# A change to a kernel

A Trainium2 kernel in raw Bass. Each change is traced through the code before it is run; then its result is given, and at the end why.

## The inputs

From the reference program:

~~~python
D_MODEL = 1024
BATCH = 1
SEQ = 1024
DEPTH = 2
N_DIFF_HEADS = 4
DIFF_QK_DIM = 64
DIFF_V_DIM = 2 * DIFF_QK_DIM
ATTN_WIDTH = N_DIFF_HEADS * DIFF_V_DIM
Q_BLOCK = 128
SSD_HEAD_DIM = 64
SSD_WIDTH = D_MODEL // 2
SSD_HEADS = SSD_WIDTH // SSD_HEAD_DIM
SSD_GROUPS = 2
SSD_HEADS_PER_GROUP = SSD_HEADS // SSD_GROUPS
SSD_STATE = 64
SSD_CONV = 5
SSD_CHUNK = 128
SSD_CONV_CH = SSD_WIDTH + 2 * SSD_GROUPS * SSD_STATE
DT_MIN = 1e-3
DT_MAX = 1e-1
Q_COLS = N_DIFF_HEADS * 2 * DIFF_QK_DIM
K_COLS = Q_COLS
V_COLS = ATTN_WIDTH
Z_COLS = SSD_WIDTH
DT_COLS = 2 * SSD_HEADS
IN_COLS = Q_COLS + K_COLS + V_COLS + Z_COLS + SSD_CONV_CH + DT_COLS
SPLIT_POINTS = [Q_COLS, Q_COLS + K_COLS, Q_COLS + K_COLS + V_COLS,
                Q_COLS + K_COLS + V_COLS + Z_COLS,
                Q_COLS + K_COLS + V_COLS + Z_COLS + SSD_CONV_CH]
MIX_WIDTH = ATTN_WIDTH + SSD_WIDTH
FOURIER_GROUPS = 4
FOURIER_GROUP_DIM = D_MODEL // FOURIER_GROUPS
MOE_GROUPS = 4
MOE_TOP_K = 2
~~~

The reference program's inputs, by name, type and shape:

~~~text
x: float32 [1, 1024, 1024]
norm_mix: float32 [2, 1024]
norm_ffn: float32 [2, 1024]
w_in: float32 [1, 1024, 2832]
q_norm: float32 [1, 64]
k_norm: float32 [1, 64]
lambda_q1: float32 [1, 64]
lambda_k1: float32 [1, 64]
lambda_q2: float32 [1, 64]
lambda_k2: float32 [1, 64]
attn_subln: float32 [1, 128]
conv_w: float32 [1, 5, 768]
conv_b: float32 [1, 768]
dt_bias: float32 [1, 2, 8]
a_log: float32 [1, 2, 8]
d_skip: float32 [1, 8]
ssd_norm: float32 [1, 512]
w_out: float32 [1, 1024, 1024]
w_fourier: float32 [1, 1024, 1024]
router_group_w: float32 [2, 1024, 4]
router_group_b: float32 [2, 4]
router_expert_w: float32 [2, 1024, 4, 8]
router_expert_b: float32 [2, 4, 8]
expert_w1: float32 [2, 32, 1024, 256]
expert_w3: float32 [2, 32, 1024, 256]
expert_w2: float32 [2, 32, 256, 1024]
~~~

## The kernel

This version passes the check below. Parts that the changes do not touch are left out, as marked.

~~~python
from contextlib import ExitStack, contextmanager
# ... lines 2 to 7 stand in the diff
ACT = mybir.ActivationFunctionType
AX = mybir.AxisListType.X
P = 128
D = 1024
SEQ = 1024
T = SEQ // P
KT = D // P
# ... lines 15 to 24 left out
EXPERTS = 32
GROUPS = 4
PER_GROUP = EXPERTS // GROUPS
HID = 256
MAX_BLOCKS = 48
SLOT_BLOCKS = MAX_BLOCKS + 1
BIG = 1.0e30
# ... lines 32 to 37 stand in the diff
    if isinstance(value, int) and value <= 0:
        return
    eng.wait_ge(sem, value)
class Chain:
    def __init__(self, eng, sem):
        self.eng, self.sem, self.n = eng, sem, 0
    def __call__(self, ins):
        ins.then_inc(self.sem, 1)
        self.n = self.n + 1
        self.eng.wait_ge(self.sem, self.n)
def tt(e, out, a, b, op):
    return e.tensor_tensor(out=out, in0=a, in1=b, op=op)
def load_constants(nc, g):
# ... lines 51 to 70 stand in the diff
            @block.scalar
            def _(act):
# ... lines 73 to 79 left out
                act.dma_start(g.dtb[:, 0:16], io["dt_bias"][0].rearrange("a h -> (a h)").partition_broadcast(P)).then_inc(cst, 16)
                act.dma_start(g.dtb[:, 16:32], io["a_log"][0].rearrange("a h -> (a h)").partition_broadcast(P)).then_inc(cst, 16)
                act.dma_start(g.dskip[:], io["d_skip"][0].partition_broadcast(P)).then_inc(cst, 16)
                for n, name in enumerate(("lambda_q1", "lambda_k1", "lambda_q2", "lambda_k2")):
                    if n < 2:
                        act.dma_start(lam4[:, n, :], io[name][0].partition_broadcast(P)).then_inc(cst, 16)
# ... lines 86 to 89 left out
                act.wait_ge(cst, 16 * n_cst)
                nc.scalar.activation(g.dtb[:, 16:32], g.dtb[:, 16:32], ACT.Exp).then_inc(es, 1)
# ... lines 92 to 102 stand in the diff
                pe.wait_ge(cst, 16 * n_cst)
                nc.tensor.transpose(g.ps[:, 0, 0:N_ROWS], rows[0:N_ROWS, :], g.ident[0:N_ROWS, 0:N_ROWS]).then_inc(rt, 1)
            @block.vector
            def _(dve):
                step = Chain(dve, ds)
                dve.wait_ge(rowl, 16 * 10)
                dve.wait_ge(cst, 16 * n_cst)
                step(tt(nc.vector, lamp[:, 0, :], lam4[:, 0, :], lam4[:, 1, :], ALU.mult))
                step(tt(nc.vector, lamp[:, 1, :], lam4[:, 2, :], lam4[:, 3, :], ALU.mult))
                nc.vector.tensor_reduce(out=lams[:], in_=lamp[:], axis=AX, op=ALU.add).then_inc(ls, 1)
# ... lines 113 to 115 left out
                step(nc.vector.tensor_scalar(g.dtb[:, 16:32], g.dtb[:, 16:32], -1.0, None, ALU.mult))
                dve.wait_ge(rt, 1)
                step(nc.vector.tensor_copy(g.vecs[:, 0:N_ROWS], g.ps[:, 0, 0:N_ROWS]))
                for h in range(HEADS):
                    step(nc.vector.tensor_scalar(g.qscale[:, h:h + 1], g.vecs[:, ROW_QN:ROW_QN + 1],
                                                 QK ** -0.5 / SLOPES[h], None, ALU.mult))
# ... lines 122 to 128 stand in the diff
        gb, junk, ss, rs = sb("gain_b", [P, D]), sb("squares", [P, D]), sb("sumsq", [P, T]), sb("rstd", [P, T])
        gl, ssr, rsr = g.sem(f"gain_loaded_{tag}"), g.sem(f"sumsq_ready_{tag}"), g.sem(f"rstd_step_{tag}")
        hr, tr = g.sem(f"h_ready_{tag}"), g.sem(f"h_transposed_{tag}")
        ea, ed = g.sem(f"hT_low_ready_{tag}"), g.sem(f"hT_high_ready_{tag}")
        with nc.Block() as block:
# ... lines 134 to 139 stand in the diff
                    if first:
                        act.wait_ge(g.x_loaded, 16 * T)
# ... lines 142 to 145 left out
                for t in range(T):
# ... lines 147 to 149 left out
                    nc.scalar.activation(order(hT, t, 0), g.ps[:, 2 * (t % 2), :].rearrange("p (j n) -> p j n", n=P),
                                         ACT.Copy).then_inc(ea, 1)
            @block.gpsimd
            def _(pool):
                for t in range(T):
                    pool.wait_ge(ssr, t + 1)
                    nc.gpsimd.tensor_scalar(rs[:, t:t + 1], ss[:, t:t + 1], 1.0 / D, EPS, ALU.mult, ALU.add).then_inc(rsr, 1)
                    pool.wait_ge(rsr, 2 * t + 1)
                    tt(nc.gpsimd, rs[:, t:t + 1], rs[:, t:t + 1], g.mhalf[:, 0:1], ALU.pow).then_inc(rsr, 1)
            @block.vector
            def _(dve):
                dve.wait_ge(gl, 16)
                if first:
                    dve.wait_ge(g.x_loaded, 16 * T)
                def normed(t):
                    dve.wait_ge(rsr, 2 * t + 2)
                    if slots < T:
                        wait(dve, tr, t - slots + 1)
                    nc.vector.scalar_tensor_tensor(out=h[:, t % slots, :], in0=g.x[:, t, :], scalar=rs[:, t:t + 1], in1=gb[:],
                                                   op0=ALU.mult, op1=ALU.mult).then_inc(hr, 1)
                normed(0)
                for t in range(T):
# ... lines 172 to 174 left out
                    nc.vector.tensor_copy(order(hT, t, 1), g.ps[:, 2 * (t % 2) + 1, :].rearrange("p (j n) -> p j n", n=P)).then_inc(ed, 1)
            @block.tensor
            def _(pe):
                for t in range(T):
                    pe.wait_ge(hr, t + 1)
                    wait(pe, ea, t - 1)
                    wait(pe, ed, t - 1)
                    hv = h[:, t % slots, :]
                    for j in range(KT):
                        src = hv[:, j * P:(j + 1) * P] if blocked else hv.rearrange("p (q j) -> p j q", j=KT)[:, j, :]
                        last = nc.tensor.transpose(g.ps[:, 2 * (t % 2) + j // 4, (j % 4) * P:(j % 4 + 1) * P], src, g.ident[:])
                    last.then_inc(tr, 1)
# ... lines 187 to 189 left out
def order_tile(hT, t, half):
    return hT[:, 4 * half:4 * half + 4, t * P:(t + 1) * P]
def ssd_project(nc, g, hT, xbcT, xs, mixed, draw):
    io = g.io
    w_in = io["w_in"][0].rearrange("(p j) n -> p j n", j=KT)
    with ExitStack() as ctx:
        sb = lambda n, s: ctx.enter_context(nc.sbuf_tensor(n, s, F32))
        wx, wz, wd = sb("w_xbc", [P, KT, XBC]), sb("w_z", [P, KT, HALF]), sb("w_dt", [P, KT, 16])
        acc = sb("conv_acc", [P, 2, SEQ])
        wl, pr, ev = g.sem("w_xbc_loaded"), g.sem("ssd_unit_ready"), g.sem("ssd_unit_read")
        wzl, pads = g.sem("w_z_loaded"), g.sem("conv_pads_ready")
        cs, cv, sl, xt, xe = g.sem("conv_step"), g.sem("conv_ready"), g.sem("silu_ready"), g.sem("x_transposed"), g.sem("x_by_token_ready")
# ... lines 202 to 204 left out
            def _(sp):
                sp.dma_start(wx[:], w_in[:, :, COL_XBC:COL_XBC + XBC]).then_inc(wl, 16)
                sp.dma_start(wz[:], w_in[:, :, COL_Z:COL_Z + HALF]).then_inc(wzl, 16)
                sp.dma_start(wd[:], w_in[:, :, COL_DT:COL_DT + 16]).then_inc(wzl, 16)
            @block.gpsimd
            def _(pool):
                nc.gpsimd.memset(xbcT[:, :, 0:2], 0.0).then_inc(pads, 1)
                nc.gpsimd.memset(xbcT[:, :, SEQ + 2:SEQ + 4], 0.0).then_inc(pads, 1)
# ... lines 213 to 281 left out
def ssd_scan(nc, g, xbcT, xs, mixed, draw):
    NC = T
    with ExitStack() as ctx:
        sb = lambda n, s: ctx.enter_context(nc.sbuf_tensor(n, s, F32))
# ... lines 286 to 306 left out
        yg, sq, fin = g.sem("y_gated"), g.sem("ssd_squares_ready"), g.sem("ssd_rstd_step")
# ... lines 308 to 461 left out
def attention(nc, g, hT, mixed):
    io = g.io
    w_in = io["w_in"][0].rearrange("(p j) n -> p j n", j=KT)
    with ExitStack() as ctx:
        sb = lambda n, s: ctx.enter_context(nc.sbuf_tensor(n, s, F32))
# ... lines 467 to 470 left out
        dist = sb("negdist", [P, 1920])
# ... lines 472 to 478 left out
        dl, wl = g.sem("dist_loaded"), g.sem("w_qkv_loaded")
# ... lines 480 to 487 left out
        with nc.Block() as block:
            @block.sync
            def _(sp):
                sp.dma_start(dist[:], io["c_negdist"]).then_inc(dl, 16)
                def load(h):
                    for n in range(3):
                        sp.dma_start(w[:, :, n, :], w_in[:, :, bass.ds(h * P + n * HALF, P)]).then_inc(wl, 16)
                load(0)
                with sp.Fori(1, HEADS) as h:
                    sp.wait_ge(pj, h * T)
                    load(h)
# ... lines 499 to 606 left out
            def _(dve):
# ... lines 608 to 610 left out
                def head(h):
# ... lines 612 to 630 left out
                    for u in range(T):
                        for c in range(2):
# ... lines 633 to 636 left out
                            V.tensor_tensor_reduce(out=pr[:, u % 2, c, :], in0=g.ps[:, 2 * c:2 * c + 2, :].rearrange("p a n -> p (a n)"),
                                                   in1=dist[:, 896 - u * P:896 - u * P + SEQ], scale=nsl[:, 0:1], scalar=3.0e38,
                                                   op0=ALU.add, op1=ALU.min, accum_out=mx[:, u % 2, c:c + 1]).then_inc(ng, 1)
# ... lines 640 to 644 left out
                        V.scalar_tensor_tensor(out=cf[:, 1:2], in0=den[:, u, 0:1], scalar=g.neglam[:, 0:1], in1=cf[:, 1:2],
                                               op0=ALU.mult, op1=ALU.mult).then_inc(vs, 1)
# ... lines 647 to 649 left out
                        V.scalar_tensor_tensor(out=wt[:, u % 2, :], in0=pr[:, u % 2, 1, :], scalar=cf[:, 1:2], in1=pr[:, u % 2, 0, :],
                                               op0=ALU.mult, op1=ALU.add).then_inc(wr, 1)
                        dve.wait_ge(wr, h * T + u + 1)
                    dve.wait_ge(ofs, 2 * h + 2)
                    tt(V, mixed[:, :, bass.ds(h * VD, VD)], o[:], ors[:].unsqueeze(2).to_broadcast([P, T, VD]), ALU.mult).then_inc(fin, 1)
# ... lines 655 to 657 left out
def project_out(nc, g, tag, src, srcT, weight, scaled):
    with ExitStack() as ctx:
        w = ctx.enter_context(nc.sbuf_tensor(f"w_{tag}", [P, KT, D], F32))
        wl, tr = g.sem(f"w_loaded_{tag}"), g.sem(f"mix_transposed_{tag}")
# ... lines 662 to 664 left out
        with nc.Block() as block:
            @block.sync
            def _(sp):
                for j in range(KT):
                    sp.dma_start(w[:, j, :], wv[:, j, :]).then_inc(wl, 16)
            @block.tensor
            def _(pe):
# ... lines 672 to 680 left out
                pe.wait_ge(wl, 16 * KT)
# ... lines 682 to 690 left out
            def _(act):
                if src is not None:
                    for t in range(T):
                        act.wait_ge(tr, t + 1)
                        nc.scalar.activation(srcT[:, 0:4, t * P:(t + 1) * P], g.ps[:, 2 * (t % 2), :].rearrange("p (j n) -> p j n", n=P), ACT.Copy,
                                             scale=scaled[:, ROW_SUBLN:ROW_SUBLN + 1]).then_inc(ea, 1)
            @block.vector
            def _(dve):
                if src is not None:
                    for t in range(T):
                        dve.wait_ge(tr, t + 1)
                        for j in range(4):
                            nc.vector.tensor_scalar(srcT[:, 4 + j, t * P:(t + 1) * P], g.ps[:, 2 * (t % 2) + 1, j * P:(j + 1) * P],
                                                    scaled[:, ROW_SSDN + j:ROW_SSDN + j + 1], None, ALU.mult).then_inc(ed, 1)
# ... lines 705 to 711 stand in the diff
        sb = lambda n, s, d=F32: ctx.enter_context(nc.sbuf_tensor(f"{n}_r{layer}", s, d))
        rw, rb = sb("router_w", [P, KT, NL]), sb("router_b", [P, NL])
        gl, el = sb("group_logits", [P, T, 8]), sb("expert_logits", [P, T, EXPERTS])
# ... lines 715 to 717 left out
        m12 = sb("choice", [P, 2, T, EXPERTS])
        both, pre = sb("chosen", [P, T, EXPERTS]), sb("chosen_before", [P, T, EXPERTS])
        ge, gs, gp = sb("group_exp", [P, T, 4]), sb("group_sum", [P, T]), sb("group_p", [P, T])
        de, dn = sb("expert_exp", [P, T]), sb("expert_den", [P, T])
# ... lines 722 to 738 stand in the diff
                with nc.allow_non_contiguous_dma("router weights, rows of 4 and 32"):
                    sp.dma_start(rw[:, :, 0:GROUPS], rgw).then_inc(rl, 16)
                    sp.dma_start(rw[:, :, GROUPS:], rew).then_inc(rl, 16)
                    sp.dma_start(rb[:, 0:GROUPS], io["router_group_b"][layer].partition_broadcast(P)).then_inc(rl, 16)
                    sp.dma_start(rb[:, GROUPS:], io["router_expert_b"][layer].rearrange("g e -> (g e)").partition_broadcast(P)).then_inc(rl, 16)
            @block.tensor
            def _(pe):
                pe.wait_ge(rl, 64)
                for t in range(T):
                    for j in range(KT):
                        last = nc.tensor.matmul(g.ps[:, 0, t * NL:(t + 1) * NL], hT[:, j, t * P:(t + 1) * P], rw[:, j, :], start=j == 0, stop=j == KT - 1)
                last.then_inc(lr, 1)
                pe.wait_ge(ch, 1)
                for t in range(T):
# ... lines 753 to 758 stand in the diff
                nc.scalar.activation(ge[:], ge[:], ACT.Exp).then_inc(ge_r, 1)
                act.wait_ge(gd, 2)
                nc.scalar.activation(de[:], de[:], ACT.Exp).then_inc(ge_r, 1)
            @block.vector
            def _(dve):
# ... lines 764 to 776 left out
                tt(V, ge[:], gl[:, :, 0:GROUPS], gm[:, :, 0:1].to_broadcast([P, T, GROUPS]), ALU.subtract).then_inc(gd, 1)
# ... lines 778 to 784 left out
                tt(V, de[:], em[:, :, 1], em[:, :, 0], ALU.subtract).then_inc(gd, 1)
# ... lines 786 to 792 left out
                tt(V, cnt[:], pre[:, T - 1, :], both[:, T - 1, :], ALU.add).then_inc(ch, 1)
# ... lines 794 to 799 left out
                dve.wait_ge(rr, 1)
# ... lines 801 to 804 left out
                for s in (1, 2, 4, 8, 16):
                    step(V.tensor_copy(dst[:, 0:s], src[:, 0:s]))
                    step(tt(V, dst[:, s:], src[:, s:], src[:, 0:EXPERTS - s], ALU.add))
                    src, dst = dst, (inc2 if dst is inc else inc)
                end, start = src, dst
                step(tt(V, start[:], end[:], nb[:], ALU.subtract))
                step(V.tensor_scalar(start[:], start[:], float(P), None, ALU.mult))
                step(tt(V, rk[:], g.ps[:, 1, 0:T * EXPERTS].rearrange("p (t n) -> p t n", n=EXPERTS), cE(start[:]), ALU.add))
# ... lines 813 to 854 stand in the diff
            for i in range(2):
                step(i, 0)
                step(i, 1)
            with eng.Fori(2, PAIRS) as i:
                with eng.If(i <= m):
                    step(i, 0)
                    step(i, 1)
                with eng.Else():
                    eng.nop()
            if finish:
                finish(m)
# ... lines 866 to 901 stand in the diff
            @block.tensor
# ... lines 903 to 910 stand in the diff
                    last.then_inc(xt, 1)
                def transpose_hidden(k, s):
                    pe.wait_ge(hr, k + 1)
# ... lines 914 to 918 left out
                def down(k, s, turn):
                    pe.wait_ge(he, k + 1)
                    pe.wait_ge(w2l[s], 16 * (turn + 1))
                    wait(pe, yea, k)
                    wait(pe, yed, k)
                    for half in range(2):
# ... lines 925 to 939 stand in the diff
                        transpose_hidden(k - 1, 1 - s)
                    transpose_x(k + 1, 1 - s, i + s)
                    if not first:
                        down(k - 1, 1 - s, i - 1 + s)
                def finish(m):
                    transpose_hidden(2 * m + 1, 1)
                    down(2 * m + 1, 1, m)
# ... lines 947 to 976 stand in the diff
                    nc.vector.tensor_copy(hT[:].rearrange("p j n -> p (j n)"), g.ps[:, 4, 0:2 * P]).then_inc(he, 1)
                def copy_y(k, s, stored):
# ... lines 979 to 994 stand in the diff
                    copy_hidden(2 * m + 1)
                    copy_y(2 * m + 1, 1, 16 * m)
                pairs(dve, step, finish)
# ... lines 998 to 1019 stand in the diff
                        if k == 0:
                            step(ins)
                    ins.then_inc(ad, 1)
            @block.sync
            def _(sp):
                if last_layer:
                    for t in range(T):
                        sp.wait_ge(ad, t + 1)
                        base = t // 4 + 2 * P * (t % 4)
                        sp.dma_start(g.io["out"][0, base:base + 2 * P - 1:2, :], g.x[:, t, :]).then_inc(out, 16)
                    sp.wait_ge(out, 16 * T)
def fourier(nc, g, hT, fT):
    io = g.io
    with ExitStack() as ctx:
        sb = lambda n, s: ctx.enter_context(nc.sbuf_tensor(n, s, F32))
# ... lines 1035 to 1041 left out
        with nc.Block() as block:
            @block.sync
            def _(sp):
                sp.dma_start(dch[:], io["c_dft_channels"].rearrange("(a p) n -> p a n", p=P)).then_inc(cl, 16)
                for par in range(2):
                    for cs in range(2):
                        sp.dma_start(dsq[:, par, cs, :, :], io["c_dft_tokens"][par, cs].rearrange("(a p) n -> p a n", p=P)).then_inc(sl, 16)
# ... lines 1049 to 1070 left out
            def _(act):
                for u in range(0, T * 4, 2):
                    t, gr = u // 4, u % 4
                    act.wait_ge(p1, u + 1)
                    nc.scalar.activation(ab[:, t, :, gr * 256:(gr + 1) * 256], g.ps[:, u % 4, :].rearrange("p (a n) -> p a n", a=2), ACT.Copy).then_inc(r1[0], 1)
                for c in range(KT):
                    act.wait_ge(p2, c + 1)
                    wait(act, fr, 2 * (c - 1))
                    nc.scalar.activation(ev[:, c % 2, :], g.ps[:, 4 + 2 * (c % 2), :], ACT.Copy).then_inc(er, 1)
            @block.vector
            def _(dve):
                for u in range(1, T * 4, 2):
                    t, gr = u // 4, u % 4
                    dve.wait_ge(p1, u + 1)
                    nc.vector.tensor_copy(ab[:, t, :, gr * 256:(gr + 1) * 256], g.ps[:, u % 4, :].rearrange("p (a n) -> p a n", a=2)).then_inc(r1[1], 1)
                for c in range(KT):
                    dve.wait_ge(er, c + 1)
                    for n, op in enumerate((ALU.add, ALU.subtract)):
                        tt(nc.vector, fT[:, c, n * HALF:(n + 1) * HALF], ev[:, c % 2, :], g.ps[:, 5 + 2 * (c % 2), :], op).then_inc(fr, 1)
# ... lines 1090 to 1093 left out
    before = nc.snapshot_sems()
# ... lines 1095 to 1097 left out
def build(nc, io):
    with ExitStack() as ctx:
        g = Shared()
# ... lines 1101 to 1116 stand in the diff
            sc = lambda n, s: c0.enter_context(nc.sbuf_tensor(n, s, F32))
            hT, mixed = sc("hT_mix0", [P, KT, SEQ]), sc("mixed", [P, T, D])
            with nc.sbuf_tensor("h_mix0", [P, 2, D], F32) as h:
                with stage(nc):
                    norm_transpose(nc, g, "mix0", io["norm_mix"][0], hT, h, order_natural, False, first=True)
# ... lines 1122 to 1132 left out
        for layer in range(2):
            if layer == 1:
                with nc.sbuf_tensor("hT_mix1", [P, KT, SEQ], F32) as hT:
                    with nc.sbuf_tensor("h_mix1", [P, 2, D], F32) as h:
                        with stage(nc):
                            norm_transpose(nc, g, "mix1", io["norm_mix"][1], hT, h, order_tile, True)
                    with stage(nc):
                        fourier(nc, g, hT, hT)
                    with stage(nc):
# ... lines 1142 to 1150 stand in the diff
                combine(nc, g, layer, layer == 1)
_INS = ['x', 'norm_mix', 'norm_ffn', 'w_in', 'q_norm', 'k_norm', 'lambda_q1', 'lambda_k1', 'lambda_q2', 'lambda_k2',
        'attn_subln', 'conv_w', 'conv_b', 'dt_bias', 'a_log', 'd_skip', 'ssd_norm', 'w_out', 'w_fourier',
        'router_group_w', 'router_group_b', 'router_expert_w', 'router_expert_b', 'expert_w1', 'expert_w3', 'expert_w2']
def shape_constants():
# ... lines 1156 to 1163 stand in the diff
    tokens = []
# ... lines 1165 to 1171 stand in the diff
    import concourse.bacc as _bacc
    from concourse.bass_utils import run_bass_kernel_spmd as _run
    nc = _bacc.Bacc("TRN2", target_bir_lowering=False, num_devices=1)
    arrays, io = {}, {}
# ... lines 1176 to 1178 left out
        io[name] = nc.dram_tensor(f"in_{name}", a.shape, F32, kind="ExternalInput").ap()
# ... lines 1180 to 1183 left out
~~~

## The check

Each version is built for the chip and then run in the instruction-level simulator with its race detector on. The run must end, and the outputs must be finite and agree with the reference within bounds. A version can fail by a data race, a semaphore race, a deadlock, NaN or inf, wrong values, a read of memory that it has not written, or a refusal by the build. The simulator fills memory that was never written with NaN and refuses most reads of bytes that still belong to an earlier tile.

## Change 1, to the kernel above

~~~diff
--- before.py
+++ after.py
@@ -2,6 +2,7 @@
 import concourse.bass as bass
 from concourse import mybir
 F32 = mybir.dt.float32
+F32R = mybir.dt.float32r
 I32 = mybir.dt.int32
 U32 = mybir.dt.uint32
 ALU = mybir.AluOpType
@@ -32,6 +33,7 @@
 EPS = 1e-6
 SLOPES = [2.0 ** (-8.0 * (h + 1) / HEADS) for h in range(HEADS)]
 LAMBDA_INIT = 0.8 - 0.6
+EMPTY = 1 << 20
 ROW_CONVW, ROW_CONVB, ROW_SSDN, ROW_SUBLN, ROW_QN, ROW_KN, N_ROWS = 0, 30, 36, 40, 41, 42, 43
 M_LE, M_GT, M_GE, M_LT, M_ONE = range(5)
 def wait(eng, sem, value):
@@ -51,20 +53,20 @@
     io = g.io
     with ExitStack() as ctx:
         rows = ctx.enter_context(nc.sbuf_tensor("rows", [P, P], F32))
-        zero = ctx.enter_context(nc.sbuf_tensor("zero", [P, D], F32))
         lam4 = ctx.enter_context(nc.sbuf_tensor("lam4", [P, 4, QK], F32))
         lamp = ctx.enter_context(nc.sbuf_tensor("lamp", [P, 2, QK], F32))
         lams = ctx.enter_context(nc.sbuf_tensor("lams", [P, 2], F32))
         cst, rowl = g.sem("constants_loaded"), g.sem("vector_rows_loaded")
-        zs, rt = g.sem("zero_ready"), g.sem("rows_transposed")
+        zs, rt = g.sem("minus_half_ready"), g.sem("rows_transposed")
         ds, ls, es = g.sem("dve_const_step"), g.sem("lambda_sums_ready"), g.sem("lambda_exps_ready")
-        n_cst = 8
+        n_cst = 9
         with nc.Block() as block:
             @block.sync
             def _(sp):
                 sp.dma_start(g.ident[:], io["c_ident"]).then_inc(cst, 16)
                 sp.dma_start(g.masks[:], io["c_masks"]).then_inc(cst, 16)
                 sp.dma_start(g.small[:], io["c_small"].partition_broadcast(P)).then_inc(cst, 16)
+                sp.dma_start(g.ids[:], io["c_ids"]).then_inc(cst, 16)
                 for t in range(T):
                     base = t // 4 + 2 * P * (t % 4)
                     sp.dma_start(g.x[:, t, :], io["x"][0, base:base + 2 * P - 1:2, :]).then_inc(g.x_loaded, 16)
@@ -92,11 +94,7 @@
             @block.gpsimd
             def _(pool):
                 nc.gpsimd.memset(g.mhalf[:], -0.5).then_inc(zs, 1)
-                nc.gpsimd.memset(zero[:], 0.0).then_inc(zs, 1)
-                pool.wait_ge(zs, 2)
-                for b in range(SLOT_BLOCKS):
-                    pool.dma_start(g.slots[b * P:(b + 1) * P, :], zero[:]).then_inc(g.slots_cleared, 16)
-                pool.wait_ge(g.slots_cleared, 16 * SLOT_BLOCKS)
+                pool.wait_ge(zs, 1)
             @block.tensor
             def _(pe):
                 pe.wait_ge(rowl, 16 * 10)
@@ -122,7 +120,7 @@
                     step(nc.vector.memset(g.negslope[:, h:h + 1], -SLOPES[h]))
                 step(nc.vector.tensor_scalar(g.vecs[:, ROW_SUBLN:ROW_SUBLN + 1], g.vecs[:, ROW_SUBLN:ROW_SUBLN + 1],
                                              1.0 - LAMBDA_INIT, None, ALU.mult))
-def norm_transpose(nc, g, tag, gain, hT, h, order, blocked, first=False):
+def norm_transpose(nc, g, tag, gain, hT, h, order, blocked, first=False, stored=None):
     slots = h.shape[1]
     with ExitStack() as ctx:
         sb = lambda n, s: ctx.enter_context(nc.sbuf_tensor(f"{n}_{tag}", s, F32))
@@ -134,6 +132,10 @@
             @block.sync
             def _(sp):
                 sp.dma_start(gb[:], gain.partition_broadcast(P)).then_inc(gl, 16)
+                if stored is not None:
+                    for t in range(T):
+                        sp.wait_ge(hr, t + 1)
+                        sp.dma_start(g.h_rows[t * P:(t + 1) * P, :], h[:, t, :]).then_inc(stored, 16)
             @block.scalar
             def _(act):
                 def squares(t):
@@ -705,7 +707,7 @@
                 for t in range(T):
                     dve.wait_ge(pr, t + 1)
                     tt(nc.vector, g.x[:, t, :], g.x[:, t, :], g.ps[:, 4 + 2 * (t % 2):6 + 2 * (t % 2), :].rearrange("p a n -> p (a n)"), ALU.add).then_inc(xa, 1)
-def route(nc, g, layer, hT, h):
+def route(nc, g, layer, hT):
     io = g.io
     NL = GROUPS + EXPERTS
     with ExitStack() as ctx:
@@ -722,17 +724,19 @@
         cnt, cge = sb("counts", [P, EXPERTS]), sb("count_steps", [P, EXPERTS, 8])
         nb, inc, inc2 = sb("n_blocks", [P, EXPERTS]), sb("blocks_end", [P, EXPERTS]), sb("blocks_end2", [P, EXPERTS])
         rk, rt = sb("slot_of", [P, T, EXPERTS]), sb("slot_tmp", [P, T, EXPERTS])
-        df = sb("slot_f", [P, 2, T])
+        df, si, sf = sb("slot_f", [P, 2, T]), sb("slot_parts", [P, 2, 2 * T], I32), sb("slot_parts_f", [P, 2, 2 * T])
+        hq, hb = sb("onehot_place", [P, 2 * T, P]), sb("onehot_block", [P, 2 * T, SLOT_BLOCKS])
+        pad, tab = sb("slot_empty", [P, SLOT_BLOCKS]), sb("slot_choice", [P, SLOT_BLOCKS])
         bt, bf = sb("block_cmp", [1, MAX_BLOCKS, EXPERTS]), sb("block_expert_f", [1, MAX_BLOCKS])
         npf = sb("n_pairs_f", [1, 2])
         cmp24 = sb("pair_cmp", [1, MAX_BLOCKS // 2])
         rl, lr = g.sem(f"router_loaded_{layer}"), g.sem(f"logits_ready_{layer}")
         vs, gd, ge_r = g.sem(f"dve_route_step_{layer}"), g.sem(f"softmax_in_{layer}"), g.sem(f"softmax_exp_{layer}")
-        ch, rr, sd = g.sem(f"chosen_ready_{layer}"), g.sem(f"ranks_ready_{layer}"), g.sem(f"slots_ready_{layer}")
-        sc = g.sem(f"scattered_{layer}")
+        ch, rr = g.sem(f"chosen_ready_{layer}"), g.sem(f"ranks_ready_{layer}")
+        ohr, tbr = g.sem(f"onehots_ready_{layer}"), g.sem(f"slot_choices_ready_{layer}")
         rgw = io["router_group_w"][layer].rearrange("(p j) g -> p j g", j=KT)
         rew = io["router_expert_w"][layer].rearrange("(p j) g e -> p j (g e)", j=KT)
-        iota_e, grp_e, iota_b, j128 = (g.small[:, a:b] for a, b in ((0, 32), (32, 64), (64, 112), (112, 120)))
+        iota_e, grp_e, j128, iota_b, iota_p = (g.small[:, a:b] for a, b in ((0, 32), (32, 64), (64, 72), (72, 121), (121, 249)))
         with nc.Block() as block:
             @block.sync
             def _(sp):
@@ -753,6 +757,10 @@
                     nc.tensor.matmul(g.ps[:, 1, t * EXPERTS:(t + 1) * EXPERTS], g.masks[:, M_LT * P:(M_LT + 1) * P], both[:, t, :], start=True, stop=False)
                     nc.tensor.matmul(g.ps[:, 1, t * EXPERTS:(t + 1) * EXPERTS], g.masks[:, M_ONE * P:(M_ONE + 1) * P], pre[:, t, :], start=False, stop=True)
                 nc.tensor.matmul(g.ps[:, 2, 0:EXPERTS], g.masks[:, M_ONE * P:(M_ONE + 1) * P], cnt[:], start=True, stop=True).then_inc(rr, 1)
+                pe.wait_ge(ohr, 1)
+                for m in range(2 * T):
+                    last = nc.tensor.matmul(g.ps[:, 3, 0:SLOT_BLOCKS], hq[:, m, :], hb[:, m, :], start=m == 0, stop=m == 2 * T - 1)
+                last.then_inc(tbr, 1)
             @block.scalar
             def _(act):
                 act.wait_ge(gd, 1)
@@ -813,42 +821,51 @@
                 for k in range(2):
                     step(tt(V, rt[:], rk[:], m12[:, k], ALU.mult))
                     step(V.tensor_reduce(out=df[:, k, :], in_=rt[:], axis=AX, op=ALU.add))
-                V.tensor_copy(g.slot_i[:], df[:]).then_inc(sd, 1)
+                M = 2 * T
+                step(V.tensor_copy(si[:, 0, :], df[:].rearrange("p k t -> p (k t)")))
+                step(V.tensor_scalar(si[:, 1, :], si[:, 0, :], P - 1, None, ALU.bitwise_and))
+                step(V.tensor_scalar(si[:, 0, :], si[:, 0, :], P.bit_length() - 1, None, ALU.arith_shift_right))
+                step(V.tensor_copy(sf[:], si[:]))
+                step(tt(V, hq[:], iota_p.unsqueeze(1).to_broadcast([P, M, P]), sf[:, 1, :].unsqueeze(2).to_broadcast([P, M, P]), ALU.is_equal))
+                step(tt(V, hb[:], iota_b.unsqueeze(1).to_broadcast([P, M, SLOT_BLOCKS]), sf[:, 0, :].unsqueeze(2).to_broadcast([P, M, SLOT_BLOCKS]), ALU.is_equal))
+                tt(V, hb[:], hb[:], g.ids[:].unsqueeze(2).to_broadcast([P, M, SLOT_BLOCKS]), ALU.mult).then_inc(ohr, 1)
                 step(tt(V, bt[:], end[0:1, :].unsqueeze(1).to_broadcast([1, MAX_BLOCKS, EXPERTS]),
-                        iota_b[0:1, :].unsqueeze(2).to_broadcast([1, MAX_BLOCKS, EXPERTS]), ALU.is_le))
+                        iota_b[0:1, 0:MAX_BLOCKS].unsqueeze(2).to_broadcast([1, MAX_BLOCKS, EXPERTS]), ALU.is_le))
                 step(V.tensor_reduce(out=bf[:], in_=bt[:], axis=AX, op=ALU.add))
                 step(V.tensor_scalar(bf[:], bf[:], float(EXPERTS - 1), None, ALU.min))
                 step(V.tensor_copy(g.block_expert[:], bf[:]))
                 step(tt(V, cmp24[:], end[0:1, EXPERTS - 1:EXPERTS].to_broadcast([1, MAX_BLOCKS // 2]), iota_b[0:1, 0:MAX_BLOCKS:2], ALU.is_gt))
                 step(V.tensor_reduce(out=npf[:, 0:1], in_=cmp24[:], axis=AX, op=ALU.add))
                 step(V.tensor_scalar(g.last_pair[:], npf[:, 0:1], -1.0, None, ALU.add))
-            @block.gpsimd
-            def _(pool):
-                pool.wait_ge(sd, 1)
-                for t in range(T):
-                    for k in range(2):
-                        pool.indirect_dma_start(out=g.slots[:, :], out_offset=bass.IndirectOffsetOnAxis(ap=g.slot_i[:, k, t:t + 1], axis=0),
-                                                in_=h[:, t, :], in_offset=None).then_inc(sc, 16)
-                pool.wait_ge(sc, 16 * 2 * T)
+                dve.wait_ge(tbr, 1)
+                step(V.tensor_scalar(pad[:], g.ps[:, 3, 0:SLOT_BLOCKS], 0.0, float(EMPTY), ALU.is_equal, ALU.mult))
+                step(V.scalar_tensor_tensor(out=tab[:], in0=g.ps[:, 3, 0:SLOT_BLOCKS], scalar=-1.0, in1=pad[:], op0=ALU.add, op1=ALU.add))
+                step(V.tensor_copy(g.slot_y[:], tab[:]))
+                step(V.tensor_scalar(g.slot_x[:], g.slot_y[:], 1, None, ALU.arith_shift_right))
 def experts(nc, g, layer):
     io = g.io
     w1 = io["expert_w1"][layer].rearrange("e (p j) n -> e p j n", j=KT)
     w3 = io["expert_w3"][layer].rearrange("e (p j) n -> e p j n", j=KT)
     w2 = io["expert_w2"][layer].rearrange("e (p j) n -> e p (j n)", j=2)
     with ExitStack() as ctx:
-        sb = lambda n, s: ctx.enter_context(nc.sbuf_tensor(f"{n}_e{layer}", s, F32))
-        w13, w2s = sb("w13", [P, 2, 2, KT, HID]), sb("w2", [P, 2, 2, D])
-        xb, xT = sb("x_block", [P, 2, D]), sb("xT_block", [P, 2, KT, P])
+        sb = lambda n, s, d=F32: ctx.enter_context(nc.sbuf_tensor(f"{n}_e{layer}", s, d))
+        raw, w2s = sb("w13_raw", [P, 2, 2, KT, HID]), sb("w2", [P, 2, 2, D])
+        wh, wl = sb("w13_hi", [P, 2, 2, KT, HID], F32R), sb("w13_lo", [P, 2, 2, KT, HID], F32R)
+        xb = sb("x_block", [P, 2, D])
+        xh, xlo = sb("xT_hi", [P, 2, KT, P], F32R), sb("xT_lo", [P, 2, KT, P], F32R)
         sg, hid, hT = sb("silu", [P, 2, HID]), sb("hidden", [P, 2, HID]), sb("hiddenT", [P, 2, P])
         yb = sb("y_block", [P, 2, D])
+        ix, iy = sb("gather_rows", [P, 2], I32), sb("scatter_rows", [P, 2], I32)
         xl = [g.sem(f"x_block_loaded{s}_{layer}") for s in range(2)]
-        w13l = [g.sem(f"w13_loaded{s}_{layer}") for s in range(2)]
+        w13l = [[g.sem(f"w{n}_loaded{s}_{layer}") for n in (1, 3)] for s in range(2)]
         w2l = [g.sem(f"w2_loaded{s}_{layer}") for s in range(2)]
         yst = [g.sem(f"y_stored{s}_{layer}") for s in range(2)]
-        xt, xea, xed = g.sem(f"xT_ready_{layer}"), g.sem(f"xT_low_read_{layer}"), g.sem(f"xT_high_read_{layer}")
+        xt, xhr, xlr = g.sem(f"x_transposed_{layer}"), g.sem(f"xT_hi_ready_{layer}"), g.sem(f"xT_lo_ready_{layer}")
+        whr, wlr = g.sem(f"w13_hi_ready_{layer}"), g.sem(f"w13_lo_ready_{layer}")
         gu, sil, hr = g.sem(f"gate_up_ready_{layer}"), g.sem(f"silu_done_{layer}"), g.sem(f"hidden_ready_{layer}")
         ht, he, yr = g.sem(f"hidden_transposed_{layer}"), g.sem(f"hiddenT_ready_{layer}"), g.sem(f"y_ready_{layer}")
         yea, yed = g.sem(f"y_low_read_{layer}"), g.sem(f"y_high_read_{layer}")
+        ixr, iyr, x0 = g.sem(f"gather_rows_ready_{layer}"), g.sem(f"scatter_rows_ready_{layer}"), g.sem(f"x_block_cleared_{layer}")
         PAIRS = MAX_BLOCKS // 2
         def pairs(eng, step, finish=None):
             m = eng.value_load(g.last_pair[0:1, 0:1], min_val=0, max_val=PAIRS - 1)
@@ -866,36 +883,46 @@
         with nc.Block() as block:
             @block.sync
             def _(sp):
-                def load_x(k, s):
-                    sp.dma_start(xb[:, s, :], g.slots[bass.ds(k * P, P), :]).then_inc(xl[s], 16)
-                load_x(0, 0)
                 def step(i, s):
                     k = 2 * i + s
-                    wait(sp, xt, k)
-                    load_x(k + 1, 1 - s)
                     e = sp.value_load(g.block_expert[0:1, bass.ds(k, 1)], min_val=0, max_val=EXPERTS - 1)
-                    wait(sp, gu, k - 1)
                     for n, w in enumerate((w1, w3)):
-                        sp.dma_start(w13[:, s, n, :, :], w[bass.ds(e, 1), :, :, :].rearrange("e p j n -> (e p) j n")).then_inc(w13l[s], 16)
+                        wait(sp, wlr, 2 * (k - 2) + n + 1)
+                        sp.dma_start(raw[:, s, n, :, :], w[bass.ds(e, 1), :, :, :].rearrange("e p j n -> (e p) j n")).then_inc(w13l[s][n], 16)
+                    wait(sp, yr, k - 1)
+                    sp.dma_start(w2s[:, s, :, :].rearrange("p j n -> p (j n)"),
+                                 w2[bass.ds(e, 1), :, :].rearrange("e p n -> (e p) n")).then_inc(w2l[s], 16)
                 pairs(sp, step)
             @block.gpsimd
             def _(pool):
-                def store_y(i, s):
-                    k = 2 * i + s
+                def gather_x(k, s, turn):
+                    wait(pool, xl[s], 16 * turn)
+                    nc.gpsimd.tensor_copy(ix[:, s:s + 1], g.slot_x[:, bass.ds(k, 1)]).then_inc(ixr, 1)
+                    wait(pool, xt, k - 1)
+                    pool.wait_ge(ixr, k + 1)
+                    pool.indirect_dma_start(out=xb[:, s, :], out_offset=None, in_=g.h_rows[:, :],
+                                            in_offset=bass.IndirectOffsetOnAxis(ap=ix[:, s:s + 1], axis=0),
+                                            bounds_check=SEQ - 1, oob_is_err=False).then_inc(xl[s], 16)
+                def scatter_y(k, s, turn):
+                    wait(pool, yst[s], 16 * turn)
+                    nc.gpsimd.tensor_copy(iy[:, s:s + 1], g.slot_y[:, bass.ds(k, 1)]).then_inc(iyr, 1)
                     pool.wait_ge(yea, k + 1)
                     pool.wait_ge(yed, k + 1)
-                    pool.dma_start(g.slots[bass.ds(k * P, P), :], yb[:, s, :]).then_inc(yst[s], 16)
+                    pool.wait_ge(iyr, k + 1)
+                    pool.indirect_dma_start(out=g.y_rows[:, :], out_offset=bass.IndirectOffsetOnAxis(ap=iy[:, s:s + 1], axis=0),
+                                            in_=yb[:, s, :], in_offset=None,
+                                            bounds_check=2 * SEQ - 1, oob_is_err=False).then_inc(yst[s], 16)
+                nc.gpsimd.memset(xb[:], 0.0).then_inc(x0, 1)
+                pool.wait_ge(x0, 1)
+                pool.wait_ge(g.h_stored[layer], 16 * T)
+                gather_x(0, 0, 0)
                 def step(i, s):
                     k = 2 * i + s
-                    e = pool.value_load(g.block_expert[0:1, bass.ds(k, 1)], min_val=0, max_val=EXPERTS - 1)
-                    wait(pool, yr, k - 1)
-                    pool.dma_start(w2s[:, s, :, :].rearrange("p j n -> p (j n)"),
-                                   w2[bass.ds(e, 1), :, :].rearrange("e p n -> (e p) n")).then_inc(w2l[s], 16)
-                    if isinstance(k, int) and k == 0:
-                        return
-                    store_y(i - 1 + s, 1 - s)
+                    gather_x(k + 1, 1 - s, i + s)
+                    if not (isinstance(k, int) and k == 0):
+                        scatter_y(k - 1, 1 - s, i - 1 + s)
                 def finish(m):
-                    store_y(m, 1)
+                    scatter_y(2 * m + 1, 1, m)
                     for s in range(2):
                         pool.wait_ge(yst[s], 16 * (m + 1))
                 pairs(pool, step, finish)
@@ -903,8 +930,8 @@
             def _(pe):
                 def transpose_x(k, s, turn):
                     pe.wait_ge(xl[s], 16 * (turn + 1))
-                    wait(pe, xea, k)
-                    wait(pe, xed, k)
+                    wait(pe, xhr, 2 * k)
+                    wait(pe, xlr, 2 * k)
                     xv = xb[:, s, :].rearrange("p (q j) -> p j q", j=KT)
                     for j in range(KT):
                         last = nc.tensor.transpose(g.ps[:, 2 + j // 4, (j % 4) * P:(j % 4 + 1) * P], xv[:, j, :], g.ident[:])
@@ -925,15 +952,18 @@
                         for j in range(2):
                             last = nc.tensor.matmul(g.ps[:, 5 + half, :], hT[:, j, :], w2s[:, s, j, half * HALF:(half + 1) * HALF], start=j == 0, stop=j == 1)
                     last.then_inc(yr, 1)
+                pe.wait_ge(x0, 1)
                 transpose_x(0, 0, 0)
                 def step(i, s):
                     k = 2 * i + s
-                    pe.wait_ge(w13l[s], 32 * (i + 1))
-                    pe.wait_ge(xea, k + 1)
-                    pe.wait_ge(xed, k + 1)
+                    pe.wait_ge(whr, 2 * k + 2)
+                    pe.wait_ge(wlr, 2 * k + 2)
+                    pe.wait_ge(xhr, 2 * k + 2)
+                    pe.wait_ge(xlr, 2 * k + 2)
                     wait(pe, hr, k - 1)
                     for j in range(KT):
-                        last = nc.tensor.matmul(g.ps[:, s, :], xT[:, s, j, :], w13[:, s, :, j, :], start=j == 0, stop=j == KT - 1)
+                        for n, (a, b) in enumerate(((xh, wh), (xh, wl), (xlo, wh))):
+                            last = nc.tensor.matmul(g.ps[:, s, :], a[:, s, j, :], b[:, s, :, j, :], start=j == 0 and n == 0, stop=j == KT - 1 and n == 2)
                     last.then_inc(gu, 1)
                     first = isinstance(k, int) and k == 0
                     if not first:
@@ -947,30 +977,44 @@
                 pairs(pe, step, finish)
             @block.scalar
             def _(act):
-                def copy_x(k, s):
+                def split_w(k, s, turn):
+                    wait(act, gu, k - 1)
+                    for n in range(2):
+                        act.wait_ge(w13l[s][n], 16 * (turn + 1))
+                        nc.scalar.activation(wh[:, s, n, :, :], raw[:, s, n, :, :], ACT.Copy).then_inc(whr, 1)
+                def split_x(k, s):
                     act.wait_ge(xt, k + 1)
                     wait(act, gu, k - 1)
-                    nc.scalar.activation(xT[:, s, 0:4, :].rearrange("p j n -> p (j n)"), g.ps[:, 2, :], ACT.Copy).then_inc(xea, 1)
+                    for b in range(2):
+                        nc.scalar.activation(xh[:, s, 4 * b:4 * b + 4, :].rearrange("p j n -> p (j n)"), g.ps[:, 2 + b, :], ACT.Copy).then_inc(xhr, 1)
                 def copy_y(k, s, stored):
                     act.wait_ge(yr, k + 1)
                     wait(act, yst[s], stored)
                     nc.scalar.activation(yb[:, s, 0:HALF], g.ps[:, 5, :], ACT.Copy).then_inc(yea, 1)
-                copy_x(0, 0)
+                split_w(0, 0, 0)
+                split_x(0, 0)
                 def step(i, s):
                     k = 2 * i + s
+                    if s == 0:
+                        split_w(k + 1, 1, i)
                     act.wait_ge(gu, k + 1)
                     wait(act, hr, k - 1)
                     nc.scalar.activation(sg[:, s, :], g.ps[:, s, 0:HID], ACT.Silu).then_inc(sil, 1)
-                    copy_x(k + 1, 1 - s)
+                    split_x(k + 1, 1 - s)
                     if not (isinstance(k, int) and k == 0):
                         copy_y(k - 1, 1 - s, 16 * (i - 1 + s))
                 pairs(act, step, lambda m: copy_y(2 * m + 1, 1, 16 * m))
             @block.vector
             def _(dve):
-                def copy_x(k, s):
-                    dve.wait_ge(xt, k + 1)
-                    wait(dve, gu, k - 1)
-                    nc.vector.tensor_copy(xT[:, s, 4:8, :].rearrange("p j n -> p (j n)"), g.ps[:, 3, :]).then_inc(xed, 1)
+                def split_w(k, s):
+                    for n in range(2):
+                        dve.wait_ge(whr, 2 * k + n + 1)
+                        tt(nc.vector, wl[:, s, n, :, :], raw[:, s, n, :, :], wh[:, s, n, :, :].bitcast(F32), ALU.subtract).then_inc(wlr, 1)
+                def split_x(k, s):
+                    for b in range(2):
+                        dve.wait_ge(xhr, 2 * k + b + 1)
+                        tt(nc.vector, xlo[:, s, 4 * b:4 * b + 4, :].rearrange("p j n -> p (j n)"), g.ps[:, 2 + b, :],
+                           xh[:, s, 4 * b:4 * b + 4, :].rearrange("p j n -> p (j n)").bitcast(F32), ALU.subtract).then_inc(xlr, 1)
                 def copy_hidden(k):
                     dve.wait_ge(ht, k + 1)
                     wait(dve, yr, k)
@@ -979,16 +1023,18 @@
                     dve.wait_ge(yr, k + 1)
                     wait(dve, yst[s], stored)
                     nc.vector.tensor_copy(yb[:, s, HALF:], g.ps[:, 6, :]).then_inc(yed, 1)
-                copy_x(0, 0)
+                split_w(0, 0)
+                split_x(0, 0)
                 def step(i, s):
                     k = 2 * i + s
                     first = isinstance(k, int) and k == 0
                     if not first:
                         copy_hidden(k - 1)
+                    split_w(k + 1, 1 - s)
                     dve.wait_ge(sil, k + 1)
                     wait(dve, ht, k - 1)
                     tt(nc.vector, hid[:, s, :], sg[:, s, :], g.ps[:, s, HID:], ALU.mult).then_inc(hr, 1)
-                    copy_x(k + 1, 1 - s)
+                    split_x(k + 1, 1 - s)
                     if not first:
                         copy_y(k - 1, 1 - s, 16 * (i - 1 + s))
                 def finish(m):
@@ -998,22 +1044,21 @@
 def combine(nc, g, layer, last_layer):
     BUF = 4
     with ExitStack() as ctx:
-        yg = ctx.enter_context(nc.sbuf_tensor(f"y_gathered_{layer}", [P, BUF, 2, D], F32))
-        gt = [g.sem(f"y_gathered{s}_{layer}") for s in range(BUF)]
+        yg = ctx.enter_context(nc.sbuf_tensor(f"y_by_token_{layer}", [P, BUF, 2, D], F32))
+        gt = [g.sem(f"y_by_token_loaded{s}_{layer}") for s in range(BUF)]
         vs, ad, out = g.sem(f"dve_combine_step_{layer}"), g.sem(f"combined_{layer}"), g.sem(f"out_stored_{layer}")
+        yv = g.y_rows.rearrange("(t p k) n -> t p k n", p=P, k=2)
         with nc.Block() as block:
-            @block.gpsimd
-            def _(pool):
-                for t in range(T):
-                    wait(pool, ad, t - BUF + 1)
-                    for k in range(2):
-                        pool.indirect_dma_start(out=yg[:, t % BUF, k, :], out_offset=None, in_=g.slots[:, :],
-                                                in_offset=bass.IndirectOffsetOnAxis(ap=g.slot_i[:, k, t:t + 1], axis=0)).then_inc(gt[t % BUF], 16)
+            @block.scalar
+            def _(act):
+                for t in range(T):
+                    wait(act, ad, t - BUF + 1)
+                    act.dma_start(yg[:, t % BUF, :, :], yv[t]).then_inc(gt[t % BUF], 16)
             @block.vector
             def _(dve):
                 step = Chain(dve, vs)
                 for t in range(T):
-                    dve.wait_ge(gt[t % BUF], 32 * (t // BUF + 1))
+                    dve.wait_ge(gt[t % BUF], 16 * (t // BUF + 1))
                     for k in range(2):
                         ins = nc.vector.scalar_tensor_tensor(out=g.x[:, t, :], in0=yg[:, t % BUF, k, :], scalar=g.gates[:, k, t:t + 1], in1=g.x[:, t, :],
                                                              op0=ALU.mult, op1=ALU.add)
@@ -1101,16 +1146,19 @@
         g.io = io
         g.sem = lambda name: nc.alloc_semaphore(name=name)
         sb = lambda n, s, d=F32: ctx.enter_context(nc.sbuf_tensor(n, s, d))
-        g.slots = nc.dram_tensor("slots", (SLOT_BLOCKS * P, D), F32, kind="Internal").ap()
+        g.h_rows = nc.dram_tensor("h_rows", (SEQ, D), F32, kind="Internal").ap()
+        g.y_rows = nc.dram_tensor("y_rows", (2 * SEQ, D), F32, kind="Internal").ap()
         g.ps = ctx.enter_context(nc.psum_tensor("ps", [P, 8, HALF], F32))
         g.x = sb("x_sb", [P, T, D])
-        g.ident, g.masks, g.small = sb("ident", [P, P]), sb("masks", [P, 5 * P + 2]), sb("small", [P, 120])
+        g.ident, g.masks, g.small = sb("ident", [P, P]), sb("masks", [P, 5 * P + 2]), sb("small", [P, 249])
+        g.ids = sb("choice_ids", [P, 2 * T])
         g.vecs, g.dtb, g.dskip = sb("vecs", [P, 44]), sb("dt_bias_a", [P, 32]), sb("dskip", [P, 8])
         g.neglam, g.qscale, g.negslope = sb("neg_lambda", [P, 1]), sb("qscale", [P, HEADS]), sb("neg_slopes", [P, HEADS])
         g.mhalf = sb("minus_half", [P, T])
-        g.gates, g.slot_i = sb("gates", [P, 2, T]), sb("slot_i", [P, 2, T], I32)
+        g.gates = sb("gates", [P, 2, T])
+        g.slot_y, g.slot_x = sb("slot_y", [P, SLOT_BLOCKS], I32), sb("slot_x", [P, SLOT_BLOCKS], I32)
         g.block_expert, g.last_pair = sb("block_expert", [1, MAX_BLOCKS], I32), sb("last_pair", [1, 1], I32)
-        g.x_loaded, g.slots_cleared = g.sem("x_loaded"), g.sem("slots_cleared")
+        g.x_loaded, g.h_stored = g.sem("x_loaded"), [g.sem(f"h_stored_{n}") for n in range(2)]
         with stage(nc):
             load_constants(nc, g)
         with ExitStack() as c0:
@@ -1142,9 +1190,9 @@
                         project_out(nc, g, "out1", None, hT, io["w_fourier"][0], None)
             with nc.sbuf_tensor(f"hT_ffn{layer}", [P, KT, SEQ], F32) as hT, nc.sbuf_tensor(f"h_ffn{layer}", [P, T, D], F32) as h:
                 with stage(nc):
-                    norm_transpose(nc, g, f"ffn{layer}", io["norm_ffn"][layer], hT, h, order_tile, False)
+                    norm_transpose(nc, g, f"ffn{layer}", io["norm_ffn"][layer], hT, h, order_tile, False, stored=g.h_stored[layer])
                 with stage(nc):
-                    route(nc, g, layer, hT, h)
+                    route(nc, g, layer, hT)
             with stage(nc):
                 experts(nc, g, layer)
             with stage(nc):
@@ -1156,8 +1204,10 @@
     import numpy as np
     k, n = np.arange(P)[:, None], np.arange(P)[None, :]
     masks = np.concatenate([k <= n, k > n, k >= n, k < n, np.ones((P, P), bool), k < 64, k >= 64], axis=1).astype(np.float32)
-    small = np.concatenate([np.arange(32), np.arange(32) // PER_GROUP, np.arange(MAX_BLOCKS), np.arange(8) * P]).astype(np.float32)
+    small = np.concatenate([np.arange(32), np.arange(32) // PER_GROUP, np.arange(8) * P, np.arange(SLOT_BLOCKS), np.arange(P)]).astype(np.float32)
     negdist = -np.abs(k + 896 - np.arange(1920)[None, :]).astype(np.float32)
+    ids = (2 * (k[:, :, None] + P * np.arange(T)[None, None, :]) + np.arange(2)[None, :, None] + 1).astype(np.float32)
+    ids = ids.reshape(P, 2 * T)
     d = np.arange(256)
     ang = 2 * np.pi * ((d[:, None] * d[None, :]) % 256) / 256
     channels = (np.concatenate([np.cos(ang), np.sin(ang)], axis=1) / 512.0).astype(np.float32)
@@ -1165,7 +1215,7 @@
     for par in range(2):
         ang = 2 * np.pi * (((2 * np.arange(512) + par)[:, None] * np.arange(512)[None, :]) % 1024) / 1024
         tokens.append(np.stack([np.cos(ang), -np.sin(ang)]))
-    return {"c_ident": np.eye(P, dtype=np.float32), "c_masks": masks, "c_small": small, "c_negdist": negdist,
+    return {"c_ident": np.eye(P, dtype=np.float32), "c_masks": masks, "c_small": small, "c_ids": ids, "c_negdist": negdist,
             "c_dft_channels": channels, "c_dft_tokens": np.stack(tokens).astype(np.float32)}
 def kernel(**inputs):
     import numpy as _np
~~~

### Trace

1. The diff, hunk by hunk.
 - Lines 2 to 37 add `F32R` and `EMPTY = 1 << 20`.
 - `load_constants` drops the zero tile and slot clearing, adds a DMA of `c_ids`, and sets `n_cst = 9`.
 - `norm_transpose` can store `h` to `g.h_rows`, counted by `stored`.
 - `route` builds one-hots `hq` and `hb`, multiplies them into bank 3, and derives `slot_y` and `slot_x`.
 - `experts` moves the `w2s` load to sync, gathers and scatters on gpsimd, and splits weights and activations into `wh`/`wl` and `xh`/`xlo`. New semaphores are `whr`, `wlr`, `xhr`, `xlr`, `ixr`, `iyr`, `x0`.
 - `combine` reads `y_rows` with plain DMAs from the scalar queue.
 - `build` and `shape_constants` add `h_rows`, `y_rows`, `ids`, `slot_x`, `slot_y` and a 249-column `small`.

2. Does `n_cst = 9` match? Sync issues four DMAs on `cst`; scalar issues two for `dtb`, one for `dskip` and two lambdas under `if n < 2`. That is 9, if the omitted branch counts on another semaphore, which agrees with the old 8.

3. The constants: `small` has 32 + 32 + 8 + 49 + 128 = 249 columns, and the slices (64,72), (72,121), (121,249) match. `ids` has order (k, t), the same as `df` flattened by `"p k t -> p (k t)"`. Its value is 2·token + k + 1.

4. In `route`, a slot such as 300 gives block 2 and place 44. The matmul puts the id at `[44, 2]`. An empty entry becomes 0 - 1 + 1048576 = 1048575 in `slot_y`, and 524287 in `slot_x`, both above their bounds. `pe.wait_ge(ohr, 1)` precedes the matmuls and `dve.wait_ge(tbr, 1)` precedes the bank 3 reads. The values are right.

5. Space in `experts`, per partition: `raw`, `wh` and `wl` take 98304 bytes, `w2s` 16384, the four 8192-byte buffers 32768, and the small ones about 5136. The sum is 152592; with `g.x` at 32768 and a few KiB of constants it stays well under 208 KiB.

6. Gather and scatter. `gather_x(k + 1, 1 - s, i + s)` at i=1, s=0 fills slot 1 with block 3 and waits `xl[1]` for 16, the one earlier gather there. At i=23, s=1 it reads column 48 of 49. `nc.gpsimd.memset(xb[:], 0.0)` with `pool.wait_ge(x0, 1)` supplies bytes for skipped rows. `scatter_y` at i=1, s=0 handles block 1 with turn 0, which agrees with `yst[1]`. Those counts hold.

7. Are the `h` stores ordered before `experts` reuses that SBUF? Only gpsimd waits `g.h_stored[layer]`; sync loads `w2s` without that wait. The stage helper is left out, and the placement is not traced here. This remains a possible race, and the printed lines do not decide it.

8. The weight split. The producer of `whr` is scalar: before the loop `split_w(0, 0, 0)`, then in `step`:
 `if s == 0:` / `split_w(k + 1, 1, i)`.
 Each call increments `whr` twice. The consumers are `pe.wait_ge(whr, 2 * k + 2)` for every block and, on vector, `dve.wait_ge(whr, 2 * k + n + 1)` from `split_w(k + 1, 1 - s)` in every step. Is there a scalar split for blocks 2, 4, 6? At s=1 the scalar step holds only the `gu` wait, Silu, `split_x` and `copy_y`. No other line increments `whr`.

9. Trip i=0. Scalar splits block 0 (`whr`=2). At (0,0) it splits block 1 (`whr`=4). PE's block 0 needs 2 and block 1 needs 4, so both matmuls run and `gu` reaches 2. At (0,1) scalar splits nothing. Vector at (0,1) does `copy_hidden(0)`, then `split_w(2, 0)`, which waits for `whr` 5.

10. Can scalar still reach (1,0)? At (0,1) it needs `gu` 2, then `xt` 3 for `split_x(2, 0)`, then `yr` 1 for `copy_y`. PE at k=1 transposes x for block 2 after `xhr` 4 and `xlr` 4, both given by blocks 0 and 1. `down(0)` has `he` 1 from the completed `copy_hidden(0)`. So scalar proceeds.

11. Trip (1,0). Scalar calls `split_w(3, 1, 1)` after `gu` 2 and `w13l[1]` 32. Sync loads block 2 after `wlr` 1 and 2 and block 3 after `wlr` 3 and 4, all present. `whr` becomes 6. These increments release vector's `split_w(2, 0)`, though `wh` slot 0 still holds block 0. That subtraction reads `raw` slot 0 after no direct wait on `w13l[0]` for block 2. The sync queue loaded block 2 earlier than block 3, and the Trainium skill's page on DMA says the semaphore write lands after every earlier write of that SDMA engine, so whether this is reported as a race is open.

12. PE's block 2 then finds `whr` 6 and `wlr` 6, and `gu` becomes 3. Vector finishes (0,1): `hr` 2 and `xlr` 6. At (1,0) it does `copy_hidden(1)` and then `split_w(3, 1)`, waiting for `whr` 7. Scalar at (1,0) gets `gu` 3, `xt` 4 and `yr` 2, and enters (1,1).

13. Trip (1,1). Scalar executes `act.wait_ge(gu, k + 1)` with k=3, so `gu` 4. PE at k=3 first needs `pe.wait_ge(whr, 2 * k + 2)` = 8. `whr` stands at 6, and its next increments come from `split_w(5, 1, 2)` in scalar's step (2,0), behind the `gu` 4 wait. PE waits for scalar, scalar waits for PE, and vector waits for `whr` 7. Pairs 0 and 1 are unrolled outside the `If`, so no value of `last_pair` avoids it.

14. `combine` afterwards: `16 * (t // BUF + 1)` agrees with one DMA per token tile, and `yv` order (t, p, k) matches the scatter rows. It adds no fault.

15. The decisive finding is the missing even-block weight split on scalar. The cycle `gu` 4 and `whr` 8 closes on every schedule. The stale slot, the unwaited `raw` read and the `h` store are possible race reports along the way, less certain. The forecast is a hang.

Verdict before the run: it deadlocks (chance of passing: 3 in 100).

### Result

The version deadlocked.

~~~text
DeadlockException: Deadlock detected!
simulate(): machine quiescent with 7 timeline(s) still parked — deadlock:
  Core 0: PE waits for ACT, ACT waits for PE.
  The program has branches, so an instruction said to be still to come may never run.
  Core 0: PE is stuck at I-4947 (EventSemaphore, just before kernel.py:966): w13_hi_ready_0 (Sem116) is 6 and must be >= 8. ACT I-5236 (Activation, kernel.py:984) would add 1, but comes 13 instructions after I-5212, where ACT is stuck; 1 more instruction would add to it.
  Core 0: ACT is stuck at I-5212 (EventSemaphore, just before kernel.py:1002): gate_up_ready_0 (Sem118) is 3 and must be >= 4. PE I-4972 (Matmult, kernel.py:966) would add 1, but comes 25 instructions after I-4947, where PE is stuck; 2 more instructions would add to it.
  Core 0: DVE is stuck at I-5334 (TensorTensor, kernel.py:51): w13_hi_ready_0 (Sem116) is 6 and must be >= 7. ACT I-5236 (Activation, kernel.py:984) would add 1, but comes 13 instructions after I-5212, where ACT is stuck; 1 more instruction would add to it.
  Core 0: PL is stuck at I-4661 (EventSemaphore, just before kernel.py:912): y_high_read_0 (Sem125) is 1 and must be >= 2. DVE I-5345 (TensorCopy, kernel.py:1025) would add 1, but comes 6 instructions after I-5334, where DVE is stuck; 4 more instructions would add to it.
  Core 0: SP is stuck at I-4576 (DMACopy, kernel.py:893): y_ready_0 (Sem123) is 2 and must be >= 3. PE I-4995 (Matmult, kernel.py:953) would add 1, but comes 43 instructions after I-4947, where PE is stuck; 3 more instructions would add to it.
~~~

## Trying a fix

Step 13 found it: PE needs `w13_hi_ready_0` 8 against 6, ACT `gate_up_ready_0` 4 against 3. A repair must split even blocks on scalar; since sync loads nothing past block 2m+1, vector's unconditional `split_w(k + 1, 1 - s)` must also stop looking past the pair.

~~~diff
--- before.py
+++ after.py
@@ -997,4 +997,6 @@
                     k = 2 * i + s
                     if s == 0:
+                        if not (isinstance(k, int) and k == 0):
+                            split_w(k, 0, i)
                         split_w(k + 1, 1, i)
                     act.wait_ge(gu, k + 1)
@@ -1029,7 +1031,10 @@
                     k = 2 * i + s
                     first = isinstance(k, int) and k == 0
+                    if s == 0 and not first:
+                        split_w(k, 0)
                     if not first:
                         copy_hidden(k - 1)
-                    split_w(k + 1, 1 - s)
+                    if s == 0:
+                        split_w(k + 1, 1)
                     dve.wait_ge(sil, k + 1)
                     wait(dve, ht, k - 1)
~~~

Scalar and vector now split each loaded block once, so `whr` and `wlr` reach 2k+2. Vector splits block 2i before `copy_hidden(2i-1)`, which needs PE's matmul of block 2i. Slot reuse stays behind `gu`, and `raw` reuse behind `wlr`. No space is added, and nothing waits for block 2m+2's weights. The remaining risks are a hidden race on the `h` stores or numerical bounds. Chance of passing: 80 in 100.

The patched version passed the check.

The run confirms that the hang is gone and no race is reported (the patched version was not run on a chip). The patch cures the fault, giving up vector's split of block 2i during the pair before. "must also stop looking past the pair" is too wide: only the last active pair's look-ahead asks for a block that sync never loads. No run tested either hunk without the other, so the need for the vector hunk is read from the code.

## Why change 1 failed

The deciding rule comes from the code: a count that only a later instruction of a blocked engine can raise is never reached if that engine's own wait needs the engine that waits for the count. Before the change `pe.wait_ge(w13l[s], 32 * (i + 1))` took each block's weights straight from their loads, with no split between.

The missing split of the even blocks makes a second fault: `whr` is one count over all blocks, so a wait on it stands for block 2 only if blocks are split in order, and block 3's increments let block 2 run on block 0's `wh`. A third waits at the end of the loop: `split_w(k + 1, 1 - s)` in the last active pair asks for a split of weights never loaded. The hang comes before it, so no run reached it.

A chip would hang too (not run); the Trainium skill's page on debugging hangs lists unsatisfiable semaphore waits as a cause.

The trace in hindsight. The forecast was right. Steps 8, 9 and 13 decided it, and their values match the message.

Step 8 is incomplete: "holds only the `gu` wait, Silu, `split_x` and `copy_y`" omits `wait(act, hr, k - 1)`, which is 2 at k=3 and does not cause the hang. The trace also never asks who loads block 2m+2 for vector's last look-ahead.

Step 11's stale `wh` slot is a real second fault that the message does not report. Step 15 wrongly counts it among the possible race reports: in change 1 scalar writes `wh` slot 0 only once, for block 0, so the slot holds old data and no write races with its readers. In the patched version `whr` 5 and 6 come from block 2 itself, and vector's read of `raw` follows scalar's `w13l` wait for the same block. Step 7's doubt rested on a left-out stage helper and an untraced placement; the patched version passes with both unchanged, which settles the simulator only. Step 2 rested on a left-out branch.

To carry over. When a software-pipelined loop prepares the next block, check on each engine that prepares blocks that every block gets exactly one preparation over the two halves of the pair, that none is asked for past the last block loaded, and that a wait's count cannot be reached before the block it is meant for has been prepared.
